# Depthwise-conv tap matrices for the sample tokens: semaphore signalling between Pool, DVE and PE

A Trainium2 kernel in raw Bass, reviewed for correctness before it was run.

## The reference

~~~python
import jax, jax.numpy as jnp
from jax import lax
import numpy as np
D_MODEL = 1024
BATCH = 1
SEQ = 512
DEPTH = 2
DEC_BATCH = 8
DEC_SEQ = 8
PAST_LEN = 256
PAGE_SIZE = 128
N_A = DEPTH // 2
N_B = DEPTH - N_A
CONV_W = 31
N_HEADS = 16
N_KV = 4
GROUP = N_HEADS // N_KV
HEAD_DIM = D_MODEL // N_HEADS
KV_W = N_KV * HEAD_DIM
Q_W = N_HEADS * HEAD_DIM
L_CMP = 32
STRIDE = 16
CMP_R = L_CMP // STRIDE
CMP_HID = 2 * HEAD_DIM
L_SEL = 64
TOP_N = 16
WINDOW = 512
Q_BLK = 128
D_FF = (8 * D_MODEL + 3 * 256 - 1) // (3 * 256) * 256
N_MOD = 6 * DEPTH + 4
EPS = 1e-6
FORCE = 1e3
NEG = -1e30
kernel_name = 'yoco_conformer_nsa_decoder_step'
def rmsnorm(x, g):
    xf = x.astype(jnp.float32)
    y = xf * lax.rsqrt(jnp.mean(xf * xf, axis=-1, keepdims=True) + EPS)
    return (y * g.astype(jnp.float32)).astype(x.dtype)
def modulate(x, g, shift, scale):
    return rmsnorm(x, g) * (1 + scale[:, None, :]) + shift[:, None, :]
def layernorm(x, g, b):
    xf = x.astype(jnp.float32)
    mu = jnp.mean(xf, axis=-1, keepdims=True)
    var = jnp.mean(jnp.square(xf - mu), axis=-1, keepdims=True)
    y = (xf - mu) * lax.rsqrt(var + EPS) * g.astype(jnp.float32) + b.astype(jnp.float32)
    return y.astype(x.dtype)
def alibi_slopes():
    return jnp.exp2(-8.0 * jnp.arange(1, N_HEADS + 1, dtype=jnp.float32) / N_HEADS)
def masked_softmax(s, mask):
    p = jax.nn.softmax(jnp.where(mask, s, NEG), axis=-1)
    return jnp.where(mask, p, 0.0)
def swiglu(h, w_up, w_down):
    a = h @ w_up
    return (jax.nn.silu(a[..., :D_FF]) * a[..., D_FF:]) @ w_down
def conv_module(h, prev, w_pw1, b_pw1, w_dw, b_dw, ln_g, ln_b, w_pw2):
    a = h @ w_pw1 + b_pw1
    u = a[..., :D_MODEL] * jax.nn.sigmoid(a[..., D_MODEL:])
    up = jnp.concatenate([prev.astype(u.dtype), u], axis=1)
    y = lax.conv_general_dilated(up, w_dw[:, None, :].astype(up.dtype), (1,), 'VALID',
                                 dimension_numbers=('NWC', 'WIO', 'NWC'),
                                 feature_group_count=D_MODEL) + b_dw
    y = jax.nn.silu(layernorm(y, ln_g, ln_b))
    return y @ w_pw2, up[:, -(CONV_W - 1):]
def compress(x, w1, w2, pe):
    B, T = x.shape[0], x.shape[1]
    n_c = (T - L_CMP) // STRIDE + 1
    n_half = -(-T // STRIDE)
    xp = jnp.pad(x, ((0, 0), (0, n_half * STRIDE - T), (0, 0), (0, 0)))
    xp = xp.reshape(B, n_half, STRIDE, N_KV, HEAD_DIM)
    parts = []
    for r in range(CMP_R):
        seg = slice(r * STRIDE, (r + 1) * STRIDE)
        pr = jnp.einsum('bnlkd,lde->bnke', xp, w1[seg]) + jnp.einsum('ld,lde->e', pe[seg], w1[seg])
        parts.append(pr[:, r:r + n_c])
    hid = sum(parts[1:], parts[0])
    return jnp.einsum('bnke,ed->bnkd', jax.nn.silu(hid), w2)
def sel_blocks(x):
    B, T = x.shape[0], x.shape[1]
    n_s = -(-T // L_SEL)
    xp = jnp.pad(x, ((0, 0), (0, n_s * L_SEL - T), (0, 0), (0, 0)))
    return xp.reshape(B, n_s, L_SEL, N_KV, HEAD_DIM).transpose(0, 3, 1, 2, 4)
def build_ctx(kv4, w_cmp1, w_cmp2, pe_cmp):
    kc = compress(kv4[:, :, 0], w_cmp1[0], w_cmp2[0], pe_cmp[0])
    vc = compress(kv4[:, :, 1], w_cmp1[1], w_cmp2[1], pe_cmp[1])
    ksb = sel_blocks(kv4[:, :, 2])
    vsb = sel_blocks(kv4[:, :, 3])
    n_c, n_s = kc.shape[1], ksb.shape[2]
    cend = jnp.arange(n_c, dtype=jnp.int32) * STRIDE + (L_CMP - 1)
    i0 = jnp.arange(n_c)[:, None] * STRIDE
    j0 = jnp.arange(n_s)[None, :] * L_SEL
    m_sel = ((i0 < j0 + L_SEL) & (i0 + L_CMP > j0)).astype(jnp.float32)
    return (kc, vc, cend, m_sel, ksb, vsb)
def nsa_core(q, gate, qpos, ctx, kw, vw, kwpos, slopes):
    kc, vc, cend, m_sel, ksb, vsb = ctx
    B, Q = q.shape[0], q.shape[1]
    scale = HEAD_DIM ** -0.5
    sl = slopes.reshape(1, 1, N_KV, GROUP, 1)
    d_c = (qpos[:, None] - cend[None, :]).astype(jnp.float32)[None, :, None, None, :]
    s_c = jnp.einsum('bqkgd,bnkd->bqkgn', q, kc).astype(jnp.float32) * scale - sl * d_c
    p_c = masked_softmax(s_c, d_c >= 0)
    o_c = jnp.einsum('bqkgn,bnkd->bqkgd', p_c.astype(vc.dtype), vc)
    n_s = m_sel.shape[1]
    imp = jnp.einsum('bqkgn,ns->bqks', p_c, m_sel)
    blk = jnp.arange(n_s, dtype=jnp.int32)[None, :]
    cur = (qpos // L_SEL)[:, None]
    valid = (blk * L_SEL <= qpos[:, None])[None, :, None, :]
    forced = ((blk == 0) | (blk == cur) | (blk == cur - 1))[None, :, None, :]
    score = jnp.where(valid, imp + jnp.where(forced, FORCE, 0.0), -jnp.inf)
    _, idx = lax.top_k(score, min(TOP_N, n_s))
    bi = jnp.arange(B)[:, None, None, None]
    ki = jnp.arange(N_KV)[None, None, :, None]
    ks = ksb[bi, ki, idx]
    vs = vsb[bi, ki, idx]
    pos = idx[..., None] * L_SEL + jnp.arange(L_SEL, dtype=jnp.int32)
    d_s = (qpos[None, :, None, None, None] - pos).astype(jnp.float32)[:, :, :, None]
    s_s = jnp.einsum('bqkgd,bqknld->bqkgnl', q, ks).astype(jnp.float32) * scale - sl[..., None] * d_s
    shp = s_s.shape
    p_s = masked_softmax(s_s.reshape(shp[:4] + (-1,)), (d_s >= 0).reshape(B, Q, N_KV, 1, -1)).reshape(shp)
    o_s = jnp.einsum('bqkgnl,bqknld->bqkgd', p_s.astype(vs.dtype), vs)
    d_w = qpos[:, None] - kwpos[None, :]
    m_w = ((d_w >= 0) & (d_w < WINDOW) & (kwpos >= 0)[None, :])[None, :, None, None, :]
    s_w = jnp.einsum('bqkgd,btkd->bqkgt', q, kw).astype(jnp.float32) * scale \
        - sl * d_w.astype(jnp.float32)[None, :, None, None, :]
    p_w = masked_softmax(s_w, m_w)
    o_w = jnp.einsum('bqkgt,btkd->bqkgd', p_w.astype(vw.dtype), vw)
    g = jax.nn.sigmoid(gate.astype(jnp.float32))
    o = g[..., 0:1] * o_c + g[..., 1:2] * o_s + g[..., 2:3] * o_w
    return o.reshape(B, Q, Q_W).astype(q.dtype)
def nsa_mixer(h, w_in, w_o, ctx, q_blk, pos0, window_fn, slopes):
    B, T = h.shape[0], h.shape[1]
    nb = T // q_blk
    a = h @ w_in
    q = a[..., :Q_W].reshape(B, nb, q_blk, N_KV, GROUP, HEAD_DIM).swapaxes(0, 1)
    g = a[..., Q_W:].reshape(B, nb, q_blk, N_KV, GROUP, 3).swapaxes(0, 1)
    s0 = pos0 + q_blk * jnp.arange(nb, dtype=jnp.int32)
    def one_block(args):
        qi, gi, si = args
        qpos = si + jnp.arange(q_blk, dtype=jnp.int32)
        kw, vw, kwpos = window_fn(si)
        return nsa_core(qi, gi, qpos, ctx, kw, vw, kwpos, slopes)
    o = lax.map(one_block, (q, g, s0))
    return o.swapaxes(0, 1).reshape(B, T, Q_W) @ w_o
def setup_inputs(seed: int = 0) -> dict:
    key = jax.random.key(seed)
    ks = jax.random.split(key, 28)
    def nrm(k, shape, s):
        return jax.random.normal(k, shape, jnp.float32) * s
    n_pages = PAST_LEN // PAGE_SIZE
    n_used = DEC_BATCH * n_pages
    n_pool = n_used + n_used // 4
    page_table = jax.random.permutation(ks[3], n_pool)[:n_used].reshape(DEC_BATCH, n_pages).astype(jnp.int32)
    return {
        'x_prompt': nrm(ks[0], (BATCH, SEQ, D_MODEL), 1.0),
        'x_sample': nrm(ks[1], (DEC_BATCH, DEC_SEQ, D_MODEL), 1.0),
        'cache_kv': nrm(ks[2], (n_pool, PAGE_SIZE, 4, N_KV, HEAD_DIM), 1.0),
        'page_table': page_table,
        'state_win': nrm(ks[4], (DEC_BATCH, min(WINDOW, PAST_LEN), 2, N_KV, HEAD_DIM), 1.0),
        'state_conv': nrm(ks[5], (N_A, DEC_BATCH, CONV_W - 1, D_MODEL), 0.5),
        'c_prompt': nrm(ks[6], (BATCH, D_MODEL), 1.0),
        'c_sample': nrm(ks[7], (DEC_BATCH, D_MODEL), 1.0),
        'w_ada': nrm(ks[8], (D_MODEL, N_MOD * D_MODEL), 0.5 * D_MODEL ** -0.5),
        'b_ada': nrm(ks[9], (N_MOD * D_MODEL,), 0.01),
        'norm_g': 1.0 + nrm(ks[10], (DEPTH, 2, D_MODEL), 0.02),
        'conv_w_pw1': nrm(ks[11], (N_A, D_MODEL, 2 * D_MODEL), D_MODEL ** -0.5),
        'conv_b_pw1': nrm(ks[12], (N_A, 2 * D_MODEL), 0.01),
        'conv_w_dw': nrm(ks[13], (N_A, CONV_W, D_MODEL), CONV_W ** -0.5),
        'conv_b_dw': nrm(ks[14], (N_A, D_MODEL), 0.01),
        'conv_ln_g': 1.0 + nrm(ks[15], (N_A, D_MODEL), 0.02),
        'conv_ln_b': nrm(ks[16], (N_A, D_MODEL), 0.01),
        'conv_w_pw2': nrm(ks[17], (N_A, D_MODEL, D_MODEL), D_MODEL ** -0.5),
        'ffn_w_up': nrm(ks[18], (DEPTH, D_MODEL, 2 * D_FF), D_MODEL ** -0.5),
        'ffn_w_down': nrm(ks[19], (DEPTH, D_FF, D_MODEL), D_FF ** -0.5),
        'kv_norm_g': 1.0 + nrm(ks[20], (D_MODEL,), 0.02),
        'w_kv': nrm(ks[21], (D_MODEL, 6 * KV_W), D_MODEL ** -0.5),
        'w_cmp1': nrm(ks[22], (2, L_CMP, HEAD_DIM, CMP_HID), (L_CMP * HEAD_DIM) ** -0.5),
        'w_cmp2': nrm(ks[23], (2, CMP_HID, HEAD_DIM), CMP_HID ** -0.5),
        'pe_cmp': nrm(ks[24], (2, L_CMP, HEAD_DIM), 0.1),
        'nsa_w_in': nrm(ks[25], (N_B, D_MODEL, Q_W + 3 * N_HEADS), D_MODEL ** -0.5),
        'nsa_w_o': nrm(ks[26], (N_B, Q_W, D_MODEL), Q_W ** -0.5),
        'final_norm_g': 1.0 + nrm(ks[27], (D_MODEL,), 0.02),
    }
def reference(x_prompt, x_sample, cache_kv, page_table, state_win, state_conv,
              c_prompt, c_sample, w_ada, b_ada, norm_g,
              conv_w_pw1, conv_b_pw1, conv_w_dw, conv_b_dw, conv_ln_g, conv_ln_b, conv_w_pw2,
              ffn_w_up, ffn_w_down, kv_norm_g, w_kv, w_cmp1, w_cmp2, pe_cmp,
              nsa_w_in, nsa_w_o, final_norm_g):
    slopes = alibi_slopes()
    def trunk(x, c, conv_prev, attn_setup):
        B, T = x.shape[0], x.shape[1]
        mods = (jax.nn.silu(c) @ w_ada + b_ada).reshape(B, N_MOD, D_MODEL)
        conv_new = []
        attn, extra = None, None
        for l in range(DEPTH):
            m = mods[:, 6 * l:6 * l + 6]
            if l == N_A:
                k0 = 6 * DEPTH
                hk = modulate(x, kv_norm_g, mods[:, k0], mods[:, k0 + 1])
                kv_new = (hk @ w_kv).reshape(B, T, 6, N_KV, HEAD_DIM)
                attn, extra = attn_setup(kv_new)
            h = modulate(x, norm_g[l, 0], m[:, 0], m[:, 1])
            if l < N_A:
                y, st = conv_module(h, conv_prev[l], conv_w_pw1[l], conv_b_pw1[l], conv_w_dw[l],
                                    conv_b_dw[l], conv_ln_g[l], conv_ln_b[l], conv_w_pw2[l])
                conv_new.append(st)
            else:
                y = attn(h, nsa_w_in[l - N_A], nsa_w_o[l - N_A])
            x = x + m[:, 2][:, None, :] * y
            h = modulate(x, norm_g[l, 1], m[:, 3], m[:, 4])
            x = x + m[:, 5][:, None, :] * swiglu(h, ffn_w_up[l], ffn_w_down[l])
        k0 = 6 * DEPTH + 2
        y = modulate(x, final_norm_g, mods[:, k0], mods[:, k0 + 1])
        return y, extra, jnp.stack(conv_new)
    def prompt_setup(kv_new):
        B, T = kv_new.shape[0], kv_new.shape[1]
        ctx = build_ctx(kv_new[:, :, :4], w_cmp1, w_cmp2, pe_cmp)
        pad = ((0, 0), (WINDOW, 0), (0, 0), (0, 0))
        kw_pad = jnp.pad(kv_new[:, :, 4], pad)
        vw_pad = jnp.pad(kv_new[:, :, 5], pad)
        def window_fn(s0):
            kwpos = s0 - WINDOW + jnp.arange(WINDOW + Q_BLK, dtype=jnp.int32)
            return (lax.dynamic_slice_in_dim(kw_pad, s0, WINDOW + Q_BLK, axis=1),
                    lax.dynamic_slice_in_dim(vw_pad, s0, WINDOW + Q_BLK, axis=1), kwpos)
        def attn(h, w_in, w_o):
            return nsa_mixer(h, w_in, w_o, ctx, Q_BLK, 0, window_fn, slopes)
        kv_pages = kv_new[:, :, :4].reshape(B * T // PAGE_SIZE, PAGE_SIZE, 4, N_KV, HEAD_DIM)
        win = kv_new[:, T - min(WINDOW, T):, 4:6]
        return attn, (kv_pages, win)
    def sample_setup(kv_new):
        Bd, Tn = kv_new.shape[0], kv_new.shape[1]
        past = cache_kv[page_table].reshape(Bd, -1, 4, N_KV, HEAD_DIM)
        full = jnp.concatenate([past, kv_new[:, :, :4].astype(past.dtype)], axis=1)
        ctx = build_ctx(full, w_cmp1, w_cmp2, pe_cmp)
        win_all = jnp.concatenate([state_win, kv_new[:, :, 4:6].astype(state_win.dtype)], axis=1)
        n_buf = state_win.shape[1]
        kwpos = PAST_LEN - n_buf + jnp.arange(n_buf + Tn, dtype=jnp.int32)
        def window_fn(s0):
            return win_all[:, :, 0], win_all[:, :, 1], kwpos
        def attn(h, w_in, w_o):
            return nsa_mixer(h, w_in, w_o, ctx, 1, PAST_LEN, window_fn, slopes)
        n_keep = min(WINDOW, PAST_LEN + Tn)
        return attn, (kv_new[:, :, :4], win_all[:, win_all.shape[1] - n_keep:])
    conv0 = jnp.zeros((N_A, x_prompt.shape[0], CONV_W - 1, D_MODEL), x_prompt.dtype)
    y_prompt, (kv_prompt, win_prompt), conv_prompt = trunk(x_prompt, c_prompt, conv0, prompt_setup)
    y_sample, (kv_sample, win_sample), conv_sample = trunk(x_sample, c_sample, state_conv, sample_setup)
    return (y_prompt, y_sample, kv_prompt, kv_sample, win_prompt, win_sample, conv_prompt, conv_sample)
_drawn_inputs = setup_inputs
def setup_inputs(seed=0):
    import zlib
    import numpy as np
    out = dict(_drawn_inputs(seed))
    spreads = {}
    factors = {'b_ada': 3.013,
     'norm_g': 2.766,
     'conv_b_pw1': 5.7,
     'conv_b_dw': 8.0,
     'conv_ln_g': 8.0,
     'conv_ln_b': 29.374,
     'kv_norm_g': 8.782,
     'pe_cmp': 5.512,
     'final_norm_g': 9.92}
    for name, (base, spread) in spreads.items():
        noise = np.random.default_rng([zlib.crc32(name.encode()), seed]).standard_normal(out[name].shape)
        drawn = base * np.exp(spread * noise) if base else spread * noise
        out[name] = __import__('jax').numpy.asarray(drawn.astype(out[name].dtype))
    for name, factor in factors.items():
        out[name] = (out[name] * factor).astype(out[name].dtype)
    return out
~~~

## The kernel before

This version failed with a semaphore race:

~~~text
SemaphoreRace: DVE (I-4302) increments semaphore 133:taps_in from 2 to 3 and is not ordered after PE (I-8151)'s wait for it >= 2, which can be met by Pool (I-1002) (incremented it to 2) and also by this update: on hardware the wait may pass after either.
~~~

Parts that the change does not touch are left out, as marked.

~~~python
from contextlib import ExitStack
import concourse.bass as bass
from concourse import mybir
F32 = mybir.dt.float32
F32R = mybir.dt.float32r
I32 = mybir.dt.int32
ACT = mybir.ActivationFunctionType
ALU = mybir.AluOpType
AX = mybir.AxisListType
P = 128
D = 1024
DC = D // P
TP = 512
NB, NT = 8, 8
TS = NB * NT
T = TP + TS
HT = T // 2
CW = 31
FF = 2816
FH = FF // 2
FHC = FH // P
NH, NKV, G, HD = 16, 4, 4, 64
LC, ST = 32, 16
NCP = (TP - LC) // ST + 1
PAST = 256
NCS = (PAST + NT - LC) // ST + 1
PG = 128
NPG = PAST // PG
EPS = 1e-6
SCALE = HD ** -0.5
NKS = PAST + TS
FAR = 1e32
SLOPES = [2.0 ** (-8.0 * (h + 1) / NH) for h in range(NH)]
R_NG, R_B1, R_BDW, R_LNG, R_LNB, R_KVG, R_FING, R_PE, R_END = 0, 32, 48, 56, 64, 72, 80, 88, 120
NORMS = [(R_NG, 0, 1), (R_NG + 8, 3, 4), (R_KVG, 12, 13), (R_NG + 16, 6, 7), (R_NG + 24, 9, 10), (R_FING, 14, 15)]
GATES = [2, 5, 5, 8, 11, 11]
HALF_NORM = [1, 2, 4, 5]
HALF_RES = [0, 2, 3, 5]
UNITS = []
# ... lines 40 to 43 left out
CONV_AT = {2 * j + 5: j for j in range(DC - 2)}
ROWS_AT = {2 * j + 3: j for j in range(DC - 1)}
# ... lines 46 to 52 left out
U_FFN = [len(UNITS), 0]
UNITS += _ffn_units(0)
U_KV = len(UNITS)
UNITS += [("kv", 0, DC, _m * P, P) for _m in range(12)]
U_IN = len(UNITS)
UNITS += [("in", 0, DC, _m * P, P) for _m in range(DC)] + [("in", 0, DC, D, 3 * NH)]
U_WO = len(UNITS)
# ... lines 60 to 62 left out
NU = len(UNITS)
F_UNITS = 2 * FHC + DC
STEPS = (CW + 3) // 4
RING = 3
LOOP_PAIRS = 3
LOOPS = FHC // LOOP_PAIRS
assert 2 * LOOP_PAIRS % RING == 0
STRIP = 512
N_STRIP = 16 * D // STRIP
STRIPS_FIRST = 4
ROW_BUF = [0, 1, 2, 3, 4, 5, 6]
ROW_BANK = [0, 1, 2, 0, 1, 2, 2]
ORDER = [0, 2, 1, 3] + list(range(4, N_STRIP))
STRIPS_AHEAD = 1
STRIP_PLAN = [0, 0, 2, 2] + [1, 2] * 6
# ... lines 78 to 80 left out
RING_ADA = 3
PROMPTS = [(0, 1), (0, 3), (1, 3), (1, 1), (2, 1), (0, 2), (2, 3), (0, 0),
           (3, 3), (1, 0), (1, 2), (2, 0), (2, 2), (3, 1), (3, 2), (3, 0)]
SMP_FRONT = [2, 6, 7, 9, 10, 11, 12, 13]
SMP_BACK = [3, 8, 8, 10, 12, 12, 14, 15]
# ... lines 86 to 131 left out
ATT, ITEMS = _attention_plan()
SLOT = {m: k for k, m in enumerate(m for m in ATT if m[0] in ("score", "cmp", "s_score"))}
TURN = {m: k for k, m in enumerate(m for m in ATT if m[0] in
                                   ("turn", "s_turn", "s_oturn", "s_keys", "s_gates", "p_gates", "vc"))}
PROD = {m: k for k, m in enumerate(m for m in ATT if m[0] == "prod")}
ORD = {it: k for k, it in enumerate(ITEMS)}
# ... lines 138 to 141 left out
SPLIT_WO = ATT.index(("s_oturn", NB - 1, 0))
N_LAST = len(PROMPTS) - 1
WO_AT = {ATT.index(("prod", N_LAST, 0)): 0, ATT.index(("prod", N_LAST, 1)): 1, ATT.index(("out", len(ITEMS) - 1, 0)): 2}
assert min(WO_AT) > SPLIT_WO
KV_SLOT = {4: 0, 5: 1, 8: 2, 9: 3, 0: 4, 1: 5, 2: 6, 3: 7, 6: 8, 7: 9, 10: 10, 11: 11}
def build(nc, a, o, c):
    ctx = ExitStack()
    with ctx:
        sems = {}
        def S(name):
            if name not in sems:
                sems[name] = ctx.enter_context(nc.semaphore(name))
# ... lines 154 to 204 left out
        KT = at("KT", [P, 2, 2, 2, P], rW + 26624)
# ... lines 206 to 216 left out
        PT = at("PT", [P, 2, G * P], o2)
# ... lines 218 to 249 left out
        vc_s = at("vc_s", [NCS, NB, NKV, HD], rG)
        taps4 = at("taps4", [P, 2, 4, STEPS, 32], rG)
        ident = place("ident", [P, P])
        ones = place("ones", [P, P])
# ... lines 254 to 259 left out
        sel32 = place("sel32", [P, 32])
        wd4 = place("wd4", [P, 4, STEPS, DC])
        peb = place("peb", [P, 2])
        acoef = place("acoef", [P, DC, 1 + NB])
# ... lines 264 to 277 left out
        ps = ctx.enter_context(nc.psum_tensor("ps", [P, 8, 512], F32))
# ... lines 279 to 302 left out
        W = {"pw1": a["conv_w_pw1"][0], "pw2": a["conv_w_pw2"][0], "kv": a["w_kv"],
# ... lines 304 to 317 left out
        SPLIT_AHEAD = 3
# ... lines 319 to 330 left out
        CMP_PLAN = {0: [], 1: [], 2: [("bias", 0), ("turn", 0), ("turn", 1)], 3: [("turn", 2), ("turn", 3)],
                    4: [("hidden", 0)], 5: [("keys", 0)], 6: [("turn", 4), ("turn", 5)], 7: [("turn", 6), ("turn", 7)],
                    8: [("hidden", 1)], 9: [("keys", 1)], 10: [("pairs", 0)], 11: [("prompt", 0), ("prompt_out", 0)]}
        RT_PLAN = {0: [], 1: [0], 2: [1, 2], 3: [3, 4], 4: [5, 6], 5: [7, 8], 6: [9, 10, 11], 7: [12, 13, 14]}
# ... lines 335 to 416 left out
        def _(pool):
# ... lines 418 to 435 left out
            pool.dma_start(pgt[:], a["page_table"].rearrange("b n -> (b n)").unsqueeze(0)).then_inc(S("pg_in"), 16)
            nc.gpsimd.memset(wd4[:], 0.0).then_inc(S("wd4"), 1)
            pool.wait_ge(S("wd4"), 1)
            nc.gpsimd.memset(us4[96:P, :, (CW - 4 + NT) * NB:], 0.0).then_inc(S("wd4"), 1)
            pool.wait_ge(S("wd4"), 2)
            pool.wait_ge(S("xi_pe"), 5)
            pool.wait_ge(S("vec_dve"), 4 + 16)
            pool.wait_ge(lo_ready, 2)
            for j in range(2):
                nc.gpsimd.tensor_tensor(taps4[:, j % 2], sel32[:].unsqueeze(1).unsqueeze(1).to_broadcast([P, 4, STEPS, 32]),
                                        wd4[:, :, :, j:j + 1].to_broadcast([P, 4, STEPS, 32]), ALU.mult).then_inc(S("taps_in"), 1)
            pool.wait_ge(ada_used, 2 * STRIPS_FIRST - 1)
            for bk in range(5, 7):
# ... lines 449 to 513 left out
            for what, n, _x in ATT:
                if what == "weigh":
                    L = P * (KVI(n)[1] + 1)
                    pool.wait_ge(S("pw"), n + 1)
                    for s in (0, 2, 4, 6, 1, 3, 5, 7):
                        nc.gpsimd.tensor_tensor(Pp[:, n % 2, s, 0:L], Pp[:, n % 2, s, 0:L],
                                                wgt[:, n % 2, s:s + 1].to_broadcast([P, L]), ALU.mult).then_inc(S("scaled"), 1)
                elif what == "s_weigh":
                    pool.wait_ge(S("s_wgt"), n + 1)
                    for br in range(2):
                        nc.gpsimd.tensor_tensor(Ps[:, n % 2, br, :], Ps[:, n % 2, br, :],
                                                wgtS[:, n % 2, 1 + br:2 + br].to_broadcast([P, NKS]),
                                                ALU.mult).then_inc(S("s_scaled"), 1)
            for tb in range(5):
# ... lines 528 to 537 left out
        def _(act):
            A = nc.scalar.activation
# ... lines 540 to 690 left out
            def sample_rows(j):
                if j == 0:
                    act.wait_ge(S("wd4"), 2)
                    act.wait_ge(S("xi_act"), 9)
                act.wait_ge(tile_free, 2 * (j + 1))
# ... lines 696 to 860 left out
            def evacuate(m):
# ... lines 862 to 865 left out
                if what == "turn":
                    if freed(m):
                        act.wait_ge(S("pv"), freed(m))
                    K = NCP if x_ == 0 else P
# ... lines 870 to 933 left out
        def _(dve):
            V = nc.vector
# ... lines 936 to 942 left out
            def per_seq(ap):
                return ap.unsqueeze(3).to_broadcast([P, DC, NB, NT])
            def coefficients(k, n):
                g0, sh, sc = NORMS[k]
                dve.wait_ge(ada_ev, 2 * max(4 * (sh + 1), 4 * (sc + 1)))
                V.scalar_tensor_tensor(acoef[:], mods[:, sc * DC:(sc + 1) * DC, :], 1.0,
                                       vT[:, g0:g0 + DC].unsqueeze(2).to_broadcast([P, DC, 1 + NB]),
                                       ALU.add, ALU.mult).then_inc(S("n_a"), 1)
                dve.wait_ge(S("n_a"), n)
# ... lines 952 to 970 left out
            def residual_hi(g, m):
# ... lines 972 to 975 left out
                V.tensor_tensor(rtmp[:, m % 2, :].rearrange("p (b t) -> p b t", b=NB),
                                t[:, 1, HT - TS:HT].rearrange("p (b t) -> p b t", b=NB),
                                mods[:, gt, 1:].unsqueeze(2).to_broadcast([P, NB, NT]), ALU.mult).then_inc(S("r_s"), 1)
                V.scalar_tensor_tensor(x[:, m, HT:TP], t[:, 1, 0:TP - HT], mods[:, gt, 0:1], x[:, m, HT:TP],
                                       ALU.mult, ALU.add).then_inc(tile_free, 1)
                dve.wait_ge(S("r_s"), DC * rs + m + 1)
                V.tensor_tensor(x[:, m, TP:T], x[:, m, TP:T], rtmp[:, m % 2, :], ALU.add).then_inc(x_upd, 1)
            def end_stage(g):
# ... lines 984 to 1032 left out
                dve.wait_ge(S("n_s"), 3 * g + 1)
                V.tensor_tensor(f3, f3, r[:, TP:T].unsqueeze(1).to_broadcast([P, DC, TS]), ALU.mult).then_inc(S("n_s"), 1)
                dve.wait_ge(S("n_s"), 3 * g + 2)
                V.tensor_tensor(f4, f4, per_seq(mods[:, sh * DC:(sh + 1) * DC, 1:]), ALU.add).then_inc(S("n_s"), 1)
# ... lines 1037 to 1045 left out
            def norm3():
# ... lines 1047 to 1051 left out
                dve.wait_ge(S("n3_s"), 1)
                V.tensor_tensor(fs[:], fs[:], r[:, TP:T].unsqueeze(1).to_broadcast([P, DC, TS]), ALU.mult).then_inc(S("n3_s"), 1)
                dve.wait_ge(S("n3_s"), 2)
                V.tensor_tensor(f4, f4, per_seq(mods[:, sh * DC:(sh + 1) * DC, 1:]), ALU.add).then_inc(S("n3_s"), 1)
# ... lines 1056 to 1070 left out
            def residual(rs, m, u):
# ... lines 1072 to 1075 left out
                V.tensor_tensor(rtmp[:, m % 2, :].rearrange("p (b t) -> p b t", b=NB),
                                t[:, 1, HT - TS:HT].rearrange("p (b t) -> p b t", b=NB),
                                mods[:, g, 1:].unsqueeze(2).to_broadcast([P, NB, NT]), ALU.mult).then_inc(S("r_s"), 1)
                V.scalar_tensor_tensor(x[:, m, 0:HT], t[:, 0, :], mods[:, g, 0:1], x[:, m, 0:HT],
                                       ALU.mult, ALU.add).then_inc(S("r_p"), 1)
# ... lines 1081 to 1089 left out
            def add_squares(c0, c1):
                V.tensor_tensor(sqb[:, c0, :], sqb[:, c0, :], sqb[:, c1, :], ALU.add).then_inc(S("st_a0"), 1)
            for cc in (0, 4):
                dve.wait_ge(S("st_sq"), cc + 2)
                add_squares(cc, cc + 1)
                dve.wait_ge(S("st_sq"), cc + 4)
                add_squares(cc + 2, cc + 3)
                dve.wait_ge(S("st_a0"), 3 * (cc // 4) + 2)
                add_squares(cc, cc + 2)
                if cc == 0:
                    dve.wait_ge(S("vec_pe"), 1)
                    V.tensor_copy(vT[:], ps[:, 7, 0:R_END]).then_inc(S("vec_dve"), 1)
                    V.tensor_copy(wdT[:], ps[:, 7, R_END:R_END + 248]).then_inc(S("vec_dve"), 1)
                    V.tensor_copy(badaT[:], ps[:, 7, 384:512]).then_inc(S("vec_dve"), 1)
            dve.wait_ge(S("vec_dve"), 3)
            dve.wait_ge(S("wd4"), 1)
            V.tensor_reduce(sel32[:], ident[:].rearrange("p (g c) -> p c g", c=32), AX.X, ALU.add).then_inc(S("vec_dve"), 1)
            wd_k = wdT[:].rearrange("p (k c) -> p k c", c=DC)
            for g in range(4):
                for sh in range(4):
                    V.tensor_copy(wd4[32 * sh:32 * sh + 32, g, 0:(CW - sh + 3) // 4, :],
                                  wd_k[32 * g:32 * g + 32, sh:CW:4, :]).then_inc(S("vec_dve"), 1)
            split_lo(0)
            split_lo(1)
            dve.wait_ge(S("st_rms"), 1)
            V.reciprocal(r[:], r[:]).then_inc(S("st_r"), 1)
            dve.wait_ge(S("xi_act"), 5)
            dve.wait_ge(S("xi_dve"), 5)
            dve.wait_ge(S("vec_dve"), 3)
            dve.wait_ge(S("st_r"), 1)
            def norm0(q):
                c4 = slice(4 * q, 4 * q + 4)
                dve.wait_ge(ada_ev, 8 * (q + 1))
                V.scalar_tensor_tensor(acoef[:, c4, :], mods[:, DC + 4 * q:DC + 4 * q + 4, :], 1.0,
                                       vT[:, R_NG + 4 * q:R_NG + 4 * q + 4].unsqueeze(2).to_broadcast([P, 4, 1 + NB]),
                                       ALU.add, ALU.mult).then_inc(S("n_a"), 1)
                dve.wait_ge(S("n_a"), q + 1)
                f4 = fs[:, c4, :].rearrange("p c (b t) -> p c b t", b=NB)
                def per_seq(ap):
                    return ap.unsqueeze(3).to_broadcast([P, 4, NB, NT])
                V.tensor_tensor(f4, x[:, c4, TP:T].rearrange("p c (b t) -> p c b t", b=NB), per_seq(acoef[:, c4, 1:]),
                                ALU.mult).then_inc(S("n0_s"), 1)
                dve.wait_ge(S("n0_s"), 3 * q + 1)
                V.tensor_tensor(fs[:, c4, :], fs[:, c4, :], r[:, TP:T].unsqueeze(1).to_broadcast([P, 4, TS]), ALU.mult).then_inc(S("n0_s"), 1)
                dve.wait_ge(S("n0_s"), 3 * q + 2)
                V.tensor_tensor(f4, f4, per_seq(mods[:, c4, 1:]), ALU.add).then_inc(S("n0_s"), 1)
                def scaled(cc):
                    if cc >= 2:
                        dve.wait_ge(S("n0_lo"), cc + (cc - 2) // 4)
                    V.scalar_tensor_tensor(t2[:, cc % 2, 0:TP], x[:, cc, 0:TP], acoef[:, cc, 0:1], r[:, 0:TP],
                                           ALU.mult, ALU.mult).then_inc(S("n0_t"), 1)
                def low(cc):
                    dve.wait_ge(S("n0_hi"), cc + q + 2)
                    V.scalar_tensor_tensor(Hl[:, cc, 0:TP], t2[:, cc % 2, 0:TP], mods[:, cc, 0:1],
                                           Hh[:, cc, 0:TP].bitcast(F32), ALU.add, ALU.subtract).then_inc(S("n0_lo"), 1)
                scaled(4 * q)
                scaled(4 * q + 1)
                dve.wait_ge(S("n0_hi"), 5 * q + 1)
                V.tensor_tensor(Hl[:, c4, TP:T], fs[:, c4, :], Hh[:, c4, TP:T].bitcast(F32), ALU.subtract).then_inc(S("n0_lo"), 1)
                for cc in range(4 * q, 4 * q + 4):
                    low(cc)
                    if cc + 2 < 4 * q + 4:
                        scaled(cc + 2)
            norm0(0)
            norm0(1)
            split_lo(2)
            dve.wait_ge(S("const"), 4)
            taps = S("conv")
            odd_sum = r[:, 0:TP]
            for j in range(DC):
                ua = 2 * j
                if j:
                    split_lo(ua + SPLIT_AHEAD)
                dve.wait_ge(S("sig"), j + 1)
                ta, sg, b1 = tile(ua), t2[:, j % 2, :], vT[:, R_B1 + j:R_B1 + j + 1]
                n0 = CW - 1
                V.scalar_tensor_tensor(u_p[:, j, n0:n0 + HT], ta[:, 0, :], b1, sg[:, 0:HT], ALU.add, ALU.mult).then_inc(S("glu_p"), 1)
                V.scalar_tensor_tensor(u_p[:, j, n0 + HT:n0 + TP], ta[:, 1, 0:TP - HT], b1, sg[:, HT:TP],
                                       ALU.add, ALU.mult).then_inc(S("glu_p"), 1)
                V.scalar_tensor_tensor(u_s[:, j, n0:, :].rearrange("p t b -> p b t"), ta[:, 1, TP - HT:HT].rearrange("p (b t) -> p b t", b=NB), b1,
                                       sg[:, TP:T].rearrange("p (b t) -> p b t", b=NB), ALU.add, ALU.mult).then_inc(tile_free, 2)
                split_lo(ua + SPLIT_AHEAD if j == 0 else ua + 1 + SPLIT_AHEAD)
                if j >= 3:
                    dve.wait_ge(S("cs_pe"), j - 2)
                    V.tensor_tensor(taps4[:, (j - 1) % 2], sel32[:].unsqueeze(1).unsqueeze(1).to_broadcast([P, 4, STEPS, 32]),
                                    wd4[:, :, :, j - 1:j].to_broadcast([P, 4, STEPS, 32]), ALU.mult).then_inc(S("taps_in"), 1)
                if j == 3:
                    dve.wait_ge(S("xi_pe"), 7)
                dve.wait_ge(S("glu_p"), 2 * (j + 1))
                n0 = (CW + 1) * j
                acc, wj = [y[:, j, 0:TP], odd_sum], [wdT[:, k * DC + j:k * DC + j + 1] for k in range(3)]
                V.tensor_scalar(acc[0], u_p[:, j, 0:TP], wj[0], vT[:, R_BDW + j:R_BDW + j + 1],
                                ALU.mult, ALU.add).then_inc(taps, 1)
                if j == 0:
                    dve.wait_ge(S("n0_lo"), 10)
                else:
                    dve.wait_ge(taps, n0)
                V.tensor_scalar(acc[1], u_p[:, j, 1:1 + TP], wj[1], None, ALU.mult).then_inc(taps, 1)
                dve.wait_ge(taps, n0 + 1)
                V.scalar_tensor_tensor(acc[0], u_p[:, j, 2:2 + TP], wj[2], acc[0], ALU.mult, ALU.add).then_inc(taps, 1)
                if j == 0:
                    split_lo(ua + 1 + SPLIT_AHEAD)
                per = 4
                with dve.Fori(0, (CW - 3) // per) as i:
                    for k in range(3, 3 + per):
                        dve.wait_ge(taps, i * per + (n0 + k - 1))
                        V.scalar_tensor_tensor(acc[k % 2], u_p[:, j, bass.ds(i * per + k, TP)],
                                               wdT[:, bass.ds(i * (per * DC) + (k * DC + j), 1)], acc[k % 2],
                                               ALU.mult, ALU.add).then_inc(taps, 1)
                dve.wait_ge(taps, n0 + CW)
                V.tensor_tensor(acc[0], acc[0], acc[1], ALU.add).then_inc(taps, 1)
                if j == DC - 2:
                    dve.wait_ge(S("cs_pe"), DC - 2)
                    V.tensor_tensor(taps4[:, (DC - 1) % 2], sel32[:].unsqueeze(1).unsqueeze(1).to_broadcast([P, 4, STEPS, 32]),
                                    wd4[:, :, :, DC - 1:DC].to_broadcast([P, 4, STEPS, 32]), ALU.mult).then_inc(S("taps_in"), 1)
            dve.wait_ge(S("ln_mu"), 1)
            dve.wait_ge(S("cs_ev"), DC)
            dve.wait_ge(taps, (CW + 1) * DC)
            for cc in range(DC):
                V.tensor_tensor(y[:, cc, :], y[:, cc, :], mu[:], ALU.subtract).then_inc(S("ln_yc"), 1)
            for cc in (4, 6):
                dve.wait_ge(S("ln_sq"), cc + 2)
                V.tensor_tensor(sqb[:, cc, :], sqb[:, cc, :], sqb[:, cc + 1, :], ALU.add).then_inc(S("ln_sq2"), 1)
            dve.wait_ge(S("ln_rms"), 1)
            V.reciprocal(r[:], r[:]).then_inc(S("ln_r"), 1)
            dve.wait_ge(S("ln_r"), 1)
            dve.wait_ge(S("ln_yc"), DC)
            def ln_t(cc):
                if cc >= 2:
                    dve.wait_ge(S("ln_s"), cc - 1)
                V.tensor_tensor(t2[:, cc % 2, :], y[:, cc, :], r[:], ALU.mult).then_inc(S("ln_t"), 1)
            ln_t(0)
            ln_t(1)
            for cc in range(DC):
                if cc + 2 < DC:
                    ln_t(cc + 2)
                dve.wait_ge(S("ln_hi"), cc + 1)
                V.tensor_tensor(Hl[:, cc, :], y[:, cc, :], Hh[:, cc, :].bitcast(F32), ALU.subtract).then_inc(S("ln_lo"), 1)
            dve.wait_ge(ada_ev, 8 * 3)
            for m in range(DC - 2):
                residual(0, m, U_PW2 + m)
                split_lo(U_PW2 + m + SPLIT_AHEAD)
                add_square(0, m)
            def ffn(layer):
                for hf in range(2):
                    u0 = U_FFN[layer] + hf * F_UNITS
                    q0 = (2 * layer + hf) * FHC
                    for p in range(FHC):
                        q = q0 + p
                        split_lo(u0 + 2 * p + SPLIT_AHEAD)
                        dve.wait_ge(tile_done, u0 + 2 * p + 2)
                        dve.wait_ge(S("ff_silu"), q + 1)
                        t = halves(t2[:, q % 2, :])
                        V.tensor_tensor(t, tile(u0 + 2 * p + 1), t, ALU.mult).then_inc(tile_free, 2)
                        split_lo(u0 + 2 * p + 1 + SPLIT_AHEAD)
                        dve.wait_ge(S("ff_hi"), q + 1)
                        V.tensor_tensor(al[:, p, :], t2[:, q % 2, :], ah[:, p, :].bitcast(F32), ALU.subtract).then_inc(S("ff_lo"), 1)
                    dve.wait_ge(x_upd, DC * (1 + 3 * layer + hf))
                    for m in range(DC - 2 if hf else DC):
                        u = u0 + 2 * FHC + m
                        residual(1 + 3 * layer + hf, m, u)
                        split_lo(u + SPLIT_AHEAD)
                        if hf:
                            add_square(1 + 2 * layer, m)
            dve.wait_ge(ada_ev, 4 * N_STRIP)
            end_stage(0)
            ffn(0)
            end_stage(1)
            dve.wait_ge(S("n_lo"), 34)
            def cmp_turn(b):
                dve.wait_ge(S("ct_pe"), b + 1)
                if b == 4:
                    dve.wait_ge(S("hs_pe"), 1)
                V.tensor_copy(CPk[:, :, b % 4].rearrange("p f h n -> p h n f"),
                              ps[:, 6, :].rearrange("p (h n f) -> p h n f", h=NKV, f=8)).then_inc(S("cp_dve"), 1)
            def cmp_keys(g2):
                dve.wait_ge(S("kc_pe"), g2 + 1)
                src = ps[0:64, 6, 0:4 * NKV * NCS].rearrange("p (b h n) -> p h b n", b=4, h=NKV)
                for par in range(2):
                    V.tensor_copy(kcT_s[64 * par:64 * par + 64, :, 4 * g2:4 * g2 + 4, :], src[:, par::2]).then_inc(S("kc_dve"), 1)
            def cmp_pairs():
                dve.wait_ge(S("cr_out"), 16 * (1 + NT))
                for th in range(2 * NKV):
                    for par in range(2):
                        src = kvT[64 * (th % 2):64 * (th % 2) + 64, KV_SLOT[th // 2], par:TP:2]
                        V.tensor_copy(P2[64 * par:64 * par + 64, :, th].rearrange("p f n -> p n f"),
                                      src.rearrange("p (n f) -> p n f", f=8)).then_inc(S("p2"), 1)
            def cmp_prompt_out():
                dve.wait_ge(S("kc_pe"), 3)
                for par in range(2):
                    V.tensor_copy(kcT_p[64 * par:64 * par + 64, :, :],
                                  ps[0:64, 6, 0:G * NCP].rearrange("p (h n) -> p h n", n=NCP)).then_inc(S("kc_dve"), 1)
                dve.wait_ge(S("kc_pe"), 4)
                V.tensor_copy(vc_p[0:NCP].rearrange("p h d -> p (h d)"), ps[0:NCP, 7, 0:NKV * HD]).then_inc(S("kc_dve"), 1)
            for f in range(12):
                u = U_KV + f
                dve.wait_ge(tile_done, u + 1)
                V.tensor_copy(halves(kvT[:, KV_SLOT[f], :]), tile(u)).then_inc(tile_free, 1)
                split_lo(u + SPLIT_AHEAD)
                if f == 9:
# ... lines 1290 to 1330 left out
            def cmp_scores(n):
# ... lines 1332 to 1334 left out
                for par in range(2):
                    V.tensor_tensor(z[:, par::2], ps[:, 2 * (k % 2) + par, 0:2 * NCP].rearrange("p (g c) -> p g c", g=2),
                                    distc[:, i, :].unsqueeze(1).to_broadcast([P, 2, NCP]), ALU.add).then_inc(S("sc"), 1)
                dve.wait_ge(S("sc"), 2 * k + 2)
                V.tensor_reduce(nmin[:, n % 2, 8:12], z, AX.X, ALU.min).then_inc(S("zc"), 2)
                dve.wait_ge(S("zc"), 4 * n + 2)
                V.tensor_tensor(z, z, nmin[:, n % 2, 8:12].unsqueeze(2).to_broadcast([P, G, NCP]), ALU.subtract).then_inc(S("zc"), 1)
                dve.wait_ge(S("zc"), 4 * n + 3)
                V.tensor_tensor(z, z, slk[:, G * kv:G * kv + G].unsqueeze(2).to_broadcast([P, G, NCP]), ALU.mult).then_inc(S("zc"), 1)
            def weights(n):
                kv, i = KVI(n)
# ... lines 1346 to 1356 left out
                if i == 0:
                    V.tensor_tensor(z, z, maskc[:].unsqueeze(1).to_broadcast([P, G, NCP]), ALU.mult).then_inc(S("zmask"), 1)
                    dve.wait_ge(S("zmask"), sum(KVI(k)[1] == 0 for k in range(n + 1)))
                dve.wait_ge(W, 4 * n + 3)
                V.tensor_tensor(z, z, wgt[:, n % 2, 8:12].unsqueeze(2).to_broadcast([P, G, NCP]), ALU.mult).then_inc(W, 1)
            def s_scores(b):
                k = SLOT[("s_score", b, 0)]
# ... lines 1364 to 1389 left out
            def evacuate(m):
# ... lines 1391 to 1394 left out
                if what == "turn":
                    if freed(m):
                        dve.wait_ge(S("pv"), freed(m))
                    K = NCP if x_ == 0 else P
                    V.tensor_copy(PT[0:K, 0, :], src[0:K]).then_inc(S("pt_dve"), 1)
                elif what == "s_gates":
                    tm = t2[:, 1, 0:3 * TS].rearrange("p (f t) -> p f t", t=NT)
                    V.tensor_tensor(tm, src[:, 0:3 * TS].rearrange("p (f t) -> p f t", t=NT),
                                    tmask[:].unsqueeze(1).to_broadcast([P, 3 * NB, NT]), ALU.mult).then_inc(S("pt_dve"), 1)
                    dve.wait_ge(S("pt_dve"), j // 2 + 1)
                    V.reduce_sum(gs[:].rearrange("p a b -> p (a b)"), tm, AX.X).then_inc(S("gs_dve"), 2)
# ... lines 1406 to 1471 left out
        def _(pe):
            M = nc.tensor.matmul
# ... lines 1474 to 1534 left out
            def last_pair(g, hi, lo):
                u0 = end_unit(g)
                K = UNITS[u0][2]
# ... lines 1538 to 1551 left out
                for k in range(DC):
                    if k == 3:
                        stat_half(g, 1)
                    pe.wait_ge(S("n_lo"), 17 * g + k + 1)
                    for u in (u0, u0 + 1):
                        block_of(u, k, 0, Hh, Hl, DC)
                pe.wait_ge(lo_ready, u0 + 3)
                pe.wait_ge(tile_free, u0 + 3 - RING)
                for k in range(DC):
                    block_of(u0 + 2, k, 0, Hh, Hl, DC)
                for k in range(DC):
                    pe.wait_ge(S("n_lo"), 17 * g + 9 + k + 1)
                    for u in (u0, u0 + 1):
                        last = block_of(u, k, 1, Hh, Hl, DC)
                        if k == DC - 1:
                            last.then_inc(tile_done, 1)
                for k in range(DC):
                    last = block_of(u0 + 2, k, 1, Hh, Hl, DC)
                last.then_inc(tile_done, 1)
            def normed3(cc):
                pe.wait_ge(S("n3_lo"), cc + 2)
            pe.wait_ge(S("id_in"), 16)
            pe.wait_ge(S("c_silu"), 1)
            tr(ps[:, 6, 0:72], rows0[0:72, 4, :]).then_inc(S("c_pe"), 1)
            def block_in(bk):
                n = xi_rows[bk]
                pe.wait_ge(S(f"xi_in{ROW_BUF[bk]}"), 16)
                if ROW_BANK[bk] in ROW_BANK[:bk]:
                    before = max(k for k in range(bk) if ROW_BANK[k] == ROW_BANK[bk])
                    if before < 5:
                        pe.wait_ge(S("xi_dve"), before + 1)
                    pe.wait_ge(S("xi_act"), before + 1 if before < 5 else 2 * before - 3)
                for cc in range(DC):
                    last = tr(ps[:, 2 * ROW_BANK[bk] + cc // 4, (cc % 4) * n:(cc % 4 + 1) * n],
                              rows_in(bk)[:, cc * P:(cc + 1) * P])
                last.then_inc(S("xi_pe"), 1)
            for bk in range(2):
                block_in(bk)
            pe.wait_ge(S("const"), 4)
            pe.wait_ge(S("vec_act"), 1)
            strip_half(0, 0)
            for bk in range(2, 5):
                block_in(bk)
            strip_half(0, 1)
            pe.wait_ge(S("vec_in"), 16 * 8)
            pe.wait_ge(S("wd_in"), 16 * 3)
            tr(ps[:, 7, 0:R_END], rows0[0:R_END, 0, :])
            tr(ps[:, 7, R_END:R_END + 124], rows0[0:124, 1, :])
            tr(ps[:, 7, R_END + 124:R_END + 248], rows0[0:124, 2, :])
            tr(ps[:, 7, 384:512], rows0[:, 3, :]).then_inc(S("vec_pe"), 1)
            strip_half(1, 0)
            strip_half(1, 1)
            pe.wait_ge(S("xi_dve"), 3)
            pe.wait_ge(S("xi_act"), 3)
            pe.wait_ge(S("st_a0"), 3)
            sum_chunk(sqb[:, 0, :], 0, S("st_c0"), DC - 3, bank=4)
            pe.wait_ge(S("vec_dve"), 3)
            turn_strip(0)
            pe.wait_ge(S("st_a0"), 6)
            sum_chunk(sqb[:, 4, :], 4, S("st_c0"), DC - 3, bank=4)
            turn_strip(1)
            strip_half(2, 0)
            strip_half(2, 1)
            turn_strip(2)
            strip_half(3, 0)
            pe.wait_ge(S("st_rms"), 1)
            pe.wait_ge(S("xi_dve"), 5)
            pe.wait_ge(S("xi_act"), 5)
            def normed0(cc):
                pe.wait_ge(S("n0_lo"), cc + 2 + cc // 4)
            def first_strips(k):
                if k == 1:
                    strip_half(3, 1)
                    turn_strip(3)
                elif k == 4:
                    block_in(5)
                elif k == 6:
                    strip_half(4, 0)
            s_ = STRIPS_FIRST + STRIPS_AHEAD
            def next_strip():
                nonlocal s_
                strip(s_)
                turn_strip(s_ - 1)
                s_ += 1
            def sample_conv(j):
                pe.wait_ge(S("taps_in"), j + 1)
                pe.wait_ge(S("us4_in"), 16 * (j + 1))
                for i in range(STEPS):
                    for g in range(4):
                        last = M(ps[32 * g:32 * g + 32, 7, 2 * P:2 * P + TS], taps4[:, j % 2, g, i, :],
                                 us4[:, g, 4 * i * NB:(4 * i + NT) * NB], start=(i == 0), stop=(i == STEPS - 1))
                last.then_inc(S("cs_pe"), 1)
            dense(0, Hh, Hl, normed0, tiles=2, ahead=first_strips)
            strip_half(4, 1)
            block_in(6)
            pe.wait_ge(S("xi_act"), 9)
            for u in range(2, U_PW2):
                dense(u, Hh, Hl, midway=next_strip if STRIP_PLAN[u] > 1 else None)
                if u in CONV_AT:
                    pe.wait_ge(ada_ev, 4 * (s_ - 1))
                    sample_conv(CONV_AT[u])
                    convs += 1
                if STRIP_PLAN[u]:
                    next_strip()
            pe.wait_ge(ada_ev, 4 * (s_ - 1))
            sample_conv(DC - 2)
            convs += 1
            next_strip()
            pe.wait_ge(tile_free, U_PW2)
            for cc in range(DC):
                tr(ps[0:CW - 1, cc // 4, (cc % 4) * P:(cc % 4 + 1) * P], u_p[:, cc, TP:TP + CW - 1])
            for cc in range(DC):
                last = tr(ps[0:TS, 2 + cc // 4, (cc % 4) * P:(cc % 4 + 1) * P],
                          u_s[:, cc, CW - 1:, :].rearrange("p t b -> p (t b)"))
            last.then_inc(S("cr_pe"), 1)
            for cc in range(DC - 1):
                pe.wait_ge(S("cs_ev"), cc + 1)
                pe.wait_ge(S("conv"), (CW + 1) * (cc + 1))
                sum_chunk(y[:, cc, :], cc, S("ln_pe"), bank=4)
            next_strip()
            pe.wait_ge(ada_ev, 4 * (s_ - 1))
            sample_conv(DC - 1)
            convs += 1
            pe.wait_ge(S("cs_ev"), DC)
            pe.wait_ge(S("conv"), (CW + 1) * DC)
            sum_chunk(y[:, DC - 1, :], DC - 1, S("ln_pe"), bank=4)
            pe.wait_ge(S("ln_mu"), 1)
            for cc in (0, 1, 2, 3, 4, 6):
                pe.wait_ge(S("ln_sq"), cc + 1)
                if cc >= 4:
                    pe.wait_ge(S("ln_sq2"), cc // 2 - 1)
                sum_chunk(sqb[:, cc, :], cc, S("ln_pe"), 7, bank=4)
            for _k in range(STRIPS_LN):
                next_strip()
            def ln_ready(cc):
                pe.wait_ge(S("ln_lo"), cc + 1)
            pe.wait_ge(S("cr_ev"), 2)
            def updated(u0, hi, lo, g, ready, tiles, strips=0):
                dense(u0, hi, lo, ready, tiles=tiles)
                for m in range(DC if g is None else DC - 2):
                    if m >= tiles:
                        dense(u0 + m, hi, lo)
                    if tiles - 1 <= m < tiles - 1 + strips:
                        next_strip()
                    elif strips and m == tiles - 1 + strips:
                        turn_strip(N_STRIP - 1)
                if g is not None:
                    last_pair(g, hi, lo)
            updated(U_PW2, Hh, Hl, 0, ln_ready, RING, STRIPS_PW2)
            def ffn(layer):
                for hf in range(2):
                    u0 = U_FFN[layer] + hf * F_UNITS
                    q0 = (2 * layer + hf) * FHC
                    if hf == 0:
                        first_three(2 * layer)
                    for p in range(RING * (hf == 0), 2 * FHC):
                        dense(u0 + p, Hh, Hl)
                    def ready(cc):
                        pe.wait_ge(S("ff_lo"), q0 + cc + 1)
                    updated(u0 + 2 * FHC, ah, al, 1 + 2 * layer if hf else None, ready, 1)
            ffn(0)
            w1s = (w1k, w1v)
            def cmp_bias():
                pe.wait_ge(S("w1_in"), 32)
                pe.wait_ge(S("st_rms"), 5)
                for t in range(2):
                    for j in range(LC // 2):
                        last = M(ps[:, 6, t:t + 1], w1s[t][:, j, :], vT[:, R_PE + 16 * t + j:R_PE + 16 * t + j + 1],
                                 start=(j == 0), stop=(j == LC // 2 - 1))
                last.then_inc(S("hp_pe"), 1)
                pe.wait_ge(S("hc"), 1)
# ... lines 1723 to 1825 left out
            def turn(m):
# ... lines 1827 to 1833 left out
                K = P if br < 2 else NCP
# ... lines 1835 to 1838 left out
            def product(n, x_):
# ... lines 1840 to 1847 left out
                K = P if br < 2 else NCP
# ... lines 1849 to 1885 left out
            def s_turn(m):
# ... lines 1887 to 1891 left out
                for kb in range(3):
                    K = P if kb < 2 else TS
# ... lines 1894 to 1994 left out
_OUTS = [("y_prompt", (1, 512, 1024)), ("y_sample", (8, 8, 1024)), ("kv_prompt", (4, 128, 4, 4, 64)),
# ... lines 1996 to 2026 left out
def kernel(**inputs):
# ... lines 2028 to 2033 left out
    for group, named in ((a, inputs), (c, shape_constants())):
        for name, v in named.items():
# ... lines 2036 to 2038 left out
            group[name] = nc.dram_tensor(key, v.shape, _mybir.dt.from_np(v.dtype), kind="ExternalInput").ap()
    for name, shape in _OUTS:
        o[name] = nc.dram_tensor(f"out_{name}_dram", shape, F32, kind="ExternalOutput").ap()
# ... lines 2042 to 2045 left out
~~~

## The change

The sample-token depthwise convolution runs on PE with tap matrices in `taps4`, a two-slot buffer. Pool builds the matrices for channel chunks 0 and 1, and DVE builds the remaining six between its own prompt-conv chunks. The change gives each producer its own semaphore: Pool keeps `taps_in` and DVE counts on `taps_dve`. `sample_conv(j)` waits on `taps_in >= j + 1` for the first two chunks and on `taps_dve >= j - 1` afterwards, so no wait can be met by two engines.

~~~diff
--- before.py
+++ after.py
@@ -1171,9 +1171,9 @@
                 split_lo(ua + SPLIT_AHEAD if j == 0 else ua + 1 + SPLIT_AHEAD)
                 if j >= 3:
                     dve.wait_ge(S("cs_pe"), j - 2)
                     V.tensor_tensor(taps4[:, (j - 1) % 2], sel32[:].unsqueeze(1).unsqueeze(1).to_broadcast([P, 4, STEPS, 32]),
-                                    wd4[:, :, :, j - 1:j].to_broadcast([P, 4, STEPS, 32]), ALU.mult).then_inc(S("taps_in"), 1)
+                                    wd4[:, :, :, j - 1:j].to_broadcast([P, 4, STEPS, 32]), ALU.mult).then_inc(S("taps_dve"), 1)
                 if j == 3:
                     dve.wait_ge(S("xi_pe"), 7)
                 dve.wait_ge(S("glu_p"), 2 * (j + 1))
                 n0 = (CW + 1) * j
@@ -1200,9 +1200,9 @@
                 V.tensor_tensor(acc[0], acc[0], acc[1], ALU.add).then_inc(taps, 1)
                 if j == DC - 2:
                     dve.wait_ge(S("cs_pe"), DC - 2)
                     V.tensor_tensor(taps4[:, (DC - 1) % 2], sel32[:].unsqueeze(1).unsqueeze(1).to_broadcast([P, 4, STEPS, 32]),
-                                    wd4[:, :, :, DC - 1:DC].to_broadcast([P, 4, STEPS, 32]), ALU.mult).then_inc(S("taps_in"), 1)
+                                    wd4[:, :, :, DC - 1:DC].to_broadcast([P, 4, STEPS, 32]), ALU.mult).then_inc(S("taps_dve"), 1)
             dve.wait_ge(S("ln_mu"), 1)
             dve.wait_ge(S("cs_ev"), DC)
             dve.wait_ge(taps, (CW + 1) * DC)
             for cc in range(DC):
@@ -1633,9 +1633,9 @@
                 strip(s_)
                 turn_strip(s_ - 1)
                 s_ += 1
             def sample_conv(j):
-                pe.wait_ge(S("taps_in"), j + 1)
+                pe.wait_ge(S("taps_in") if j < 2 else S("taps_dve"), j + 1 if j < 2 else j - 1)
                 pe.wait_ge(S("us4_in"), 16 * (j + 1))
                 for i in range(STEPS):
                     for g in range(4):
                         last = M(ps[32 * g:32 * g + 32, 7, 2 * P:2 * P + TS], taps4[:, j % 2, g, i, :],
~~~

## The check

The check is the build for the chip, then a run in the instruction-level simulator with its race detector on. The run must end, and the outputs must be finite and agree with the reference within bounds. The ways it can end:

A. it passes
B. a data race: two accesses to the same memory (SBUF, PSUM or DRAM) that nothing orders, a PSUM bank conflict among them
C. a semaphore race: a wait that different increments can meet, or an increment or clear that is not ordered with a wait and can change what the wait sees
D. deadlock or hang: instructions wait on each other for ever, whether the build finds the cycle, the simulator stops, or the run times out
E. NaN or inf turns up in an output or on the way
F. wrong values: finite, but they differ from the reference by more than the check allows
G. a read of memory that was never written or still holds another tile's data, or an access out of bounds
H. the build refuses the kernel: no space, an operand or instruction that the hardware rules do not allow, or a check of the builder such as low-precision accumulation
I. the chip stops the program with an error

## The review, before the run

**The reported semaphore race.** `taps_in` now has only Pool as incrementer, with two increments. `sample_conv(0)` waits for 1 and `sample_conv(1)` waits for 2. `taps_dve` has only DVE as incrementer. Each semaphore has one in-order producer, so the old ambiguity at 2 to 3 is gone.

**Counts on `taps_dve`.** With DC = 8, `if j >= 3` fires for j = 3..7, giving five increments. `if j == DC - 2` fires once, giving six in all. PE waits for 1..6 in `sample_conv(2..7)`. The total matches, so no wait lacks increments.

**Which chunk each increment stands for.** The wait `j - 1` assumes that DVE builds chunks 2, 3, 4, 5, 6, 7 in that order. DVE program order is:
- j=3 builds chunk 2 in slot 0, count 1.
- j=4 builds chunk 3 in slot 1, count 2.
- j=5 builds chunk 4 in slot 0, count 3.
- j=6, before its conv, builds chunk 5 in slot 1, count 4.
- j=6, after its conv, the `if j == DC - 2` block builds chunk 7 (`DC - 1`) in slot 1, count 5.
- j=7 builds chunk 6 (`wd4[:, :, :, j - 1:j]`) in slot 0, count 6.

The last two are swapped relative to PE's order. `sample_conv(6)` waits for `taps_dve >= 5`, which the chunk 7 write meets. It then reads `taps4[:, 0]`, where chunk 4 still stands until DVE writes chunk 6 in trip j=7.

**Whether anything else orders that pair.** On the DVE side, the chunk 6 write waits only for `cs_pe >= 5`, which is `sample_conv(4)`. The earlier `cs_pe >= 6` wait covers `sample_conv(5)`. Neither covers `sample_conv(6)`.

On the PE side, `sample_conv(6)` also waits for `us4_in >= 112` and `ada_ev`. `sample_rows(6)` waits for `tile_free >= 14`, reached in trip j=6. `pe.wait_ge(tile_free, U_PW2)` comes after `sample_conv(6)`, and the last `tile_free` increment precedes the chunk 6 write in any case. In the conv loop, the shown DVE signals after that write are `taps_dve` = 6 and the trip-7 `conv` counts. No shown PE wait before `sample_conv(6)` needs either. The elided ACT code would have to wait on one of them to close the gap, and nothing suggests that it does.

The DVE write and the PE read of slot 0 are therefore unordered. If PE goes first, chunk 6 is convolved with chunk 4's taps. The old wait, `taps_in >= 7`, had the same swap, hidden behind the earlier report.

**Slot reuse elsewhere.** Chunks 2..5 wait for `cs_pe >= j - 2`, the last reader of their slot. Chunk 7 waits for `cs_pe >= 6`, the reader of chunk 5. `sample_conv(7)` waits for 6, which also covers chunk 7. These are safe.

**Inputs of the tap builds.** `sel32` and `wd4` are written by DVE. The Trainium skill's "VectorE: DVE Perf Modes" says same-engine order does not make a read after a write safe. Here DVE is ordered through Pool's `vec_dve >= 20`, then `taps_in`, PE and `cs_pe >= 1`. This is closed.

**Deadlock.** The `cs_pe >= 6` wait at the end of j=6 needs `sample_conv(5)` at unit 15. That needs chunk 5's taps, `split_lo(15)` and `tile_free` of about 13, all issued earlier in trip j=6 or before. No cycle is visible.

**Build, shapes and numerics.** Operands and matmul shapes are unchanged. One semaphore is added; the index 133 seen for `taps_in` leaves probable room below 256. No new uninitialised read or arithmetic appears.

**Least trusted place:** the `if j == DC - 2` block against the `taps_dve` wait of `sample_conv(6)`. The race detector should report it before any output is compared.

A 0.07, B 0.80, C 0.03, D 0.02, E 0.01, F 0.05, G 0.01, H 0.01, I 0.00

Forecast: B

## The result

The version failed with a data race.

~~~text
RaceCondition: Single-core race (core 0)
READ(taps4_118) without proper synchronization with prior op WRITE(taps4_118) which is DVE instruction #331, but this READ is only synchronized with DVE instructions through #325.
Prior Instruction I-4677 : DVE TensorTensor wait:S[cs_pe]>=5 out=[dt.float32@taps4_118_set:[[2048, 128], [1, 1024]]] in=[dt.float32@sel32_126_set:[[32, 128], [0, 4], [0, 8], [1, 32]], dt.float32@wd4_127_set+6:[[256, 128], [8, 32], [0, 32]]] op=AluOpType.mult  update:S[taps_dve]++1
Current Instruction I-9234 :  PE Matmult wait:S[us4_in]>=112 out=[dt.float32@ps_set+3840:[[4096, 32], [1, 64]]] in=[dt.float32@us4_60_set:[[1216, 128], [1, 64]], dt.float32@taps4_118_set:[[2048, 128], [1, 32]]] start_tensor_calc=True stop_tensor_calc=False tile_size=(128, 32) tile_position=(0, 0) 
~~~

## The repair

A later version passed the same check. Against the failing version:

~~~diff
--- before.py
+++ after.py
@@ -1163,22 +1163,18 @@
                 dve.wait_ge(S("sig"), j + 1)
                 ta, sg, b1 = tile(ua), t2[:, j % 2, :], vT[:, R_B1 + j:R_B1 + j + 1]
                 n0 = CW - 1
                 V.scalar_tensor_tensor(u_p[:, j, n0:n0 + HT], ta[:, 0, :], b1, sg[:, 0:HT], ALU.add, ALU.mult).then_inc(S("glu_p"), 1)
                 V.scalar_tensor_tensor(u_p[:, j, n0 + HT:n0 + TP], ta[:, 1, 0:TP - HT], b1, sg[:, HT:TP],
                                        ALU.add, ALU.mult).then_inc(S("glu_p"), 1)
                 V.scalar_tensor_tensor(u_s[:, j, n0:, :].rearrange("p t b -> p b t"), ta[:, 1, TP - HT:HT].rearrange("p (b t) -> p b t", b=NB), b1,
                                        sg[:, TP:T].rearrange("p (b t) -> p b t", b=NB), ALU.add, ALU.mult).then_inc(tile_free, 2)
                 split_lo(ua + SPLIT_AHEAD if j == 0 else ua + 1 + SPLIT_AHEAD)
-                if j >= 3:
-                    dve.wait_ge(S("cs_pe"), j - 2)
-                    V.tensor_tensor(taps4[:, (j - 1) % 2], sel32[:].unsqueeze(1).unsqueeze(1).to_broadcast([P, 4, STEPS, 32]),
-                                    wd4[:, :, :, j - 1:j].to_broadcast([P, 4, STEPS, 32]), ALU.mult).then_inc(S("taps_dve"), 1)
                 if j == 3:
                     dve.wait_ge(S("xi_pe"), 7)
                 dve.wait_ge(S("glu_p"), 2 * (j + 1))
                 n0 = (CW + 1) * j
                 acc, wj = [y[:, j, 0:TP], odd_sum], [wdT[:, k * DC + j:k * DC + j + 1] for k in range(3)]
                 V.tensor_scalar(acc[0], u_p[:, j, 0:TP], wj[0], vT[:, R_BDW + j:R_BDW + j + 1],
                                 ALU.mult, ALU.add).then_inc(taps, 1)
                 if j == 0:
                     dve.wait_ge(S("n0_lo"), 10)
@@ -1192,22 +1188,22 @@
                 per = 4
                 with dve.Fori(0, (CW - 3) // per) as i:
                     for k in range(3, 3 + per):
                         dve.wait_ge(taps, i * per + (n0 + k - 1))
                         V.scalar_tensor_tensor(acc[k % 2], u_p[:, j, bass.ds(i * per + k, TP)],
                                                wdT[:, bass.ds(i * (per * DC) + (k * DC + j), 1)], acc[k % 2],
                                                ALU.mult, ALU.add).then_inc(taps, 1)
                 dve.wait_ge(taps, n0 + CW)
                 V.tensor_tensor(acc[0], acc[0], acc[1], ALU.add).then_inc(taps, 1)
-                if j == DC - 2:
-                    dve.wait_ge(S("cs_pe"), DC - 2)
-                    V.tensor_tensor(taps4[:, (DC - 1) % 2], sel32[:].unsqueeze(1).unsqueeze(1).to_broadcast([P, 4, STEPS, 32]),
-                                    wd4[:, :, :, DC - 1:DC].to_broadcast([P, 4, STEPS, 32]), ALU.mult).then_inc(S("taps_dve"), 1)
+                if 1 <= j < DC - 1:
+                    dve.wait_ge(S("cs_pe"), j)
+                    V.tensor_tensor(taps4[:, (j + 1) % 2], sel32[:].unsqueeze(1).unsqueeze(1).to_broadcast([P, 4, STEPS, 32]),
+                                    wd4[:, :, :, j + 1:j + 2].to_broadcast([P, 4, STEPS, 32]), ALU.mult).then_inc(S("taps_dve"), 1)
             dve.wait_ge(S("ln_mu"), 1)
             dve.wait_ge(S("cs_ev"), DC)
             dve.wait_ge(taps, (CW + 1) * DC)
             for cc in range(DC):
                 V.tensor_tensor(y[:, cc, :], y[:, cc, :], mu[:], ALU.subtract).then_inc(S("ln_yc"), 1)
             for cc in (4, 6):
                 dve.wait_ge(S("ln_sq"), cc + 2)
                 V.tensor_tensor(sqb[:, cc, :], sqb[:, cc, :], sqb[:, cc + 1, :], ALU.add).then_inc(S("ln_sq2"), 1)
             dve.wait_ge(S("ln_rms"), 1)
~~~

## Which parts matter

Each of these was run through the same check:

- only the part of the repair at lines 1172 to 1175 (from `if j >= 3:`) of the failing version: deadlocked ("DeadlockException: Deadlock detected! / simulate(): machine quiescent with 14 timeline(s) still parked — deadlock: /   core 0 I-1007: parked on SemWait { wait: SyncWait { sync_type: semaphore, id: 136, ant_name: Some("cr_ev"), wait_mode: sem_ge_imm, wait_value: Some(2), wait_reg: None }, receive_overhead_ns: 8 }")
- only the part of the repair at lines 1201 to 1204 (from `if j == DC - 2:`) of the failing version: failed with a data race, as before

## Why

The fault is the order in which DVE builds the tap matrices. The wait in `sample_conv` assumes that the n-th increment of `taps_dve` stands for chunk n + 1, because chunk j waits for `j - 1`. DVE does not build the chunks in that order.

- Trips j = 3 to 6 of the `if j >= 3:` block build chunks 2, 3, 4 and 5, which are counts 1 to 4.
- At the end of trip 6, the `if j == DC - 2:` block builds chunk 7 in slot 1, which is count 5.
- At the head of trip 7, the `if j >= 3:` block builds chunk 6 in slot 0, which is count 6.

`sample_conv(6)` waits for `taps_dve >= 5`. The chunk 7 build meets that wait, but PE then reads `taps4[:, 0]`, which chunk 6 is still to fill.

The message names this pair. The write waits for `cs_pe>=5`, which is `j - 2` at j = 7, and reads `wd4_127_set+6`, which is chunk 6. The read waits for `us4_in>=112`, which is 16 * (6 + 1), and has `start_tensor_calc=True` at `tile_position=(0, 0)`: the first matmul of `sample_conv(6)`. PE is ordered only "through #325" and the write is #331. If each `split_lo` call is one DVE instruction, #325 is the chunk 7 build: two such calls and three GLU instructions lie between it and #331. The body of `split_lo` is left out, so this count is consistent but not proven.

Nothing shown orders the pair from the other side. The write's wait, `cs_pe >= 5`, covers the calls up to `sample_conv(4)`, and the earlier `cs_pe >= 6` of the tail block covers `sample_conv(5)`; neither covers `sample_conv(6)`.

The version before already had the swap: with Pool's two increments in front, `taps_in >= 7` was also met by chunk 7. Splitting the semaphore removed the semaphore race that had been reported first, and then this one appeared.

The repair deletes the block at the head and widens the block at the tail to `if 1 <= j < DC - 1:`. Trip j now builds chunk j + 1, so trips 1 to 6 give chunks 2 to 7 as counts 1 to 6. The unchanged wait of `j - 1` then names the right chunk. `dve.wait_ge(S("cs_pe"), j)` means that `sample_conv(j - 1)`, the last reader of that slot, has finished. This cures the fault: each write is ordered before its reader and after the previous reader.

Both parts are needed, as the runs of single parts show.

- **Deleting the head block only** deadlocks. In code order, PE reaches `sample_conv(2)`, which waits for `taps_dve >= 1`, before `sample_conv(5)`. DVE's only remaining increment stands after `dve.wait_ge(S("cs_pe"), DC - 2)` in trip 6, and the sixth `cs_pe` comes from `sample_conv(5)`. PE waits for DVE's increment, and DVE cannot give it until PE has passed that point. The `cr_ev` wait in the message is not on this cycle. The message shows only one of the 14 parked timelines, and its engine is not settled.
- **Changing the tail block only** still races. Chunks 2 to 6 are built twice, with 11 increments in all. The repeated build of chunk 2 at the head of trip 3 waits for `cs_pe >= 1`, and the tail of trip 2 before it for `cs_pe >= 2`; `sample_conv(2)` gives the third, so nothing shown orders the repeat with it. Count 3 is that repeat, so the `taps_dve >= 3` of `sample_conv(4)` no longer stands for chunk 4. Which pair was reported is not shown.

The repair also moves the builds of chunks 2 to 5 from the head of trip j + 1 to the tail of trip j - 1. Their order was already right, so a smaller edit that puts only chunk 6 ahead of chunk 7 may do; not run.

## On a chip

It could do harm: PE could run `sample_conv(6)` with chunk 4's taps or a half-written slot, which gives finite wrong values with nothing shown to raise an error. This rests on the code and on the Trainium skill's "Trainium Architecture — The Big Picture", which says that engines run independently and that unsynchronised access to the same memory is a real hazard. How often the timing would expose it on a chip is not shown.

## The review in hindsight

The review was right in cause and letter. The deciding step was to list what each increment of `taps_dve` stands for, rather than stop when the totals matched: six increments against waits of 1 to 6 look correct. The list showed "count 5" as chunk 7 and "count 6" as chunk 6.

It then asked whether anything else ordered the pair, from both sides. It checked the write's `cs_pe >= 5` and the PE waits before `sample_conv(6)`, and found none that helped. The message confirms the same write, the same read and the same slot.

## What to carry to other kernels

When a semaphore counts items built into a ring, write out the producer's order item by item and compare it with what each waiting value is taken to mean. Equal totals do not show that the order agrees. Check this again when a semaphore is split or renamed, since the change may clear the reported race and leave an ordering fault behind it. When builds are moved between two places in a loop, move them together: here either half alone gave a deadlock or a race.
